# A change to a kernel

A Trainium2 kernel in raw Bass. Each change is traced through the code before it is run; then its result is given, and at the end why.

## The inputs

From the reference program:

~~~python
D_MODEL = 1024
BATCH = 1
SEQ = 256
DEPTH = 2
MLSTM_INNER = 2 * D_MODEL
MLSTM_HEADS = 4
MLSTM_HEAD_DIM = MLSTM_INNER // MLSTM_HEADS
MLSTM_CONV = 4
QKV_BLOCK = 4
MLSTM_CHUNK = 128
S5_GROUP = 16
S5_GROUPS = D_MODEL // S5_GROUP
S5_STATE = 64
S5_CHUNK = 128
DT_MIN = 0.001
DT_MAX = 0.1
D_FF = 2816
N_EXPERTS = 8
TOP_K = 2
N_EVEN = (DEPTH + 1) // 2
N_ODD = DEPTH // 2
DEEPNORM_ALPHA = (2 * DEPTH) ** 0.25
DEEPNORM_BETA = (8 * DEPTH) ** -0.25
LN_EPS = 1e-5
GRID_W = 64
CTX_LEN = 256
N_MIXERS = 3
EPS = 1e-6
ROPE_BASE = 10000.0
Q_BLOCK = 128
N_MOD = 6
MLA_HEADS = 8
MLA_NOPE = 128
MLA_ROPE = 64
MLA_V = 128
MLA_Q_RANK = 384
MLA_KV_RANK = 256
HG_HEADS = 8
HG_DK = D_MODEL // HG_HEADS
HG_DV = D_MODEL // HG_HEADS
HG_CHUNK = 64
DF_HEADS = 8
DF_DQK = D_MODEL // (2 * DF_HEADS)
DF_DV = 2 * DF_DQK
D_FF_2 = -(-(8 * D_MODEL) // (3 * 256)) * 256
N_MLA = (DEPTH + N_MIXERS - 1) // N_MIXERS
N_HG = (DEPTH + N_MIXERS - 2) // N_MIXERS
N_DF = DEPTH // N_MIXERS
def setup_inputs(seed=0):
    out = dict(first_inputs(seed))
    for name, value in second_inputs(seed + 1).items():
        if name != "x":
            out[name + "_2"] = value
    return out
def setup_inputs(seed=0):
    import zlib
    import numpy as np
    out = dict(_drawn_inputs(seed))
    spreads = {}
    factors = {'ada_b': 3.279,
     'ln_mix_g': 2.729,
     'ln_mix_b': 2.83,
     'ln_ffn_g': 2.924,
     'ln_ffn_b': 2.824,
     'mlstm_conv_b': 6.962,
     'mlstm_norm_w': 8.0,
     'mlstm_skip': 8.0,
     's5_lambda_re': 64.0,
     's5_lambda_im': 40.512,
     's5_b_re': 64.0,
     's5_b_im': 64.0,
     's5_c_re': 46.016,
     's5_c_im': 64.0,
     's5_log_dt': 55.424,
     's5_b_glu': 6.132,
     'norm1_w_2': 7.053,
     'norm2_w_2': 6.452,
     'mla_q_norm_w_2': 8.0,
     'mla_kv_norm_w_2': 8.0,
     'mla_qn_w_2': 8.0,
     'mla_qr_w_2': 8.0,
     'mla_kn_w_2': 8.0,
     'mla_kr_w_2': 8.0,
     'hg_o_norm_w_2': 27.082}
    for name, (base, spread) in spreads.items():
        noise = np.random.default_rng([zlib.crc32(name.encode()), seed]).standard_normal(out[name].shape)
        drawn = base * np.exp(spread * noise) if base else spread * noise
        out[name] = jnp.asarray(drawn.astype(out[name].dtype))
    for name, factor in factors.items():
        out[name] = (out[name] * factor).astype(out[name].dtype)
    return out
~~~

## The kernel

This version passes the check below. Parts that the changes do not touch are left out, as marked.

~~~python
from contextlib import ExitStack
import numpy as np
import concourse.bass as bass
from concourse import mybir
P = 128
F32 = mybir.dt.float32
ALU = mybir.AluOpType
ACT = mybir.ActivationFunctionType
AX = mybir.AxisListType
D = 1024
T = 256
DC = D // P
# ... lines 13 to 30 left out
AH = 8
# ... lines 32 to 44 left out
def shape_constants():
    p = np.arange(P)
    parts = {}
    def put(name, a):
        full = np.zeros((P, a.shape[1]), np.float32)
# ... lines 50 to 59 left out
    put("before", np.tile((np.arange(NE)[None] < np.arange(NE)[:, None]).reshape(1, -1), (P, 1)))
# ... lines 61 to 162 left out
def build_program(nc, w, const, out):
    _, cols = shape_constants()
    tile_of, job_of = reserve(TILES), reserve(JOBS)
    with ExitStack() as ctx:
        signals = {}
        def S(name):
            if name not in signals:
                signals[name] = ctx.enter_context(nc.semaphore(name))
            return signals[name]
# ... lines 172 to 196 left out
        ident, ones = c_("ident"), c_("ones")
# ... lines 198 to 206 left out
        def wait_free(pe, j, it=None, per=0):
            if it is not None or j // NB > 0:
                pe.wait_ge(bank_out[j % NB], val(j // NB, it, per // NB))
        def wait_full(eng, j, it=None, per=0):
            eng.wait_ge(bank_full[j % NB], val(j // NB + 1, it, per // NB))
        def full(ins, j):
            ins.then_inc(bank_full[j % NB], 1)
        def out_of(ins, j):
            ins.then_inc(bank_out[j % NB], 1)
        def wait_out(eng, j, it=None, per=0):
            eng.wait_ge(bank_out[j % NB], val(j // NB + 1, it, per // NB))
        def bank(j):
            return psum[:, j % NB, :]
# ... lines 220 to 304 left out
        xtok = zs.rearrange("p c t -> p (c t)")[:, 0:2 * D].rearrange("p (a d) -> p a d", a=2)
# ... lines 306 to 355 left out
        ye = sb("ye", [P, D], work)
# ... lines 357 to 371 left out
        T2 = 2 * T
        a2 = sb("a2", [P, DC, T2], second)
        ctxT = sb("ctxT", [P, DC, T], second)
        norm_gain = sb("norm_gain", [P, DC, 2], second)
        halves = (xT, ctxT)
        work = ExitStack()
        qn = sb("qn", [P, AH, T2], work)
        qr = sb("qr", [P, AH, T2], work)
        kn = sb("kn", [P, AH, T2], work)
        vtok = sb("vtok", [P, 4, D], work)
        cq = sb("cq", [P, 3, T2], work)
        ckv = sb("ckv", [P, 2, T2], work)
        kr = sb("kr", [P, 1, T2], work)
        nstat = sb("nstat", [P, 2, T2], work)
        prob = sb("prob", [P, 2, 3, T2], work)
        smax = sb("smax", [P, 2, 16], work)
        work.close()
        nsq = prob[:, 0]
# ... lines 390 to 396 stand in the diff
        def item_at(kind, h):
            return MLA_ITEMS.index((kind, h, 1))
        def rope_bank(i):
            return psum[:, NB + i % 4, 0:T]
        def turned_rope(i):
            return kr[0:ROPE, 0, 0:T] if i == 0 else qr[0:ROPE, i - 1, 0:T]
# ... lines 403 to 405 left out
        def item_of(m):
            kind, h, n = MLA_ITEMS[m]
            rows = ROPE if kind in ("qr", "kr") else P
            weight = {"cq": "mla_q_norm_w_2", "ckv": "mla_kv_norm_w_2", "kr": "mla_kr_w_2", "qn": "mla_qn_w_2",
                      "qr": "mla_qr_w_2", "kn": "mla_kn_w_2"}[kind]
# ... lines 411 to 413 left out
        hid2 = sb("hid2", [P, FC, T2], work)
# ... lines 415 to 423 left out
        rms_sq_hg = x_rows.rearrange("p r t -> p (r t)").rearrange("p (c t) -> p c t", t=T2)
# ... lines 425 to 451 left out
        lf = sb("lf", [P, 2, AH, T2], work)
        kf = sb("kf", [P, 2, AH, T2], work)
        itok = sb("itok", [P, 4, D], work)
# ... lines 455 to 460 left out
        ek = ctxT
# ... lines 462 to 470 left out
        def att_blocks(g, cross):
            s, t = (1, 0) if cross else (0, 0)
            at = s * AH * T2 + 2 * g * T2 + T + t
            return span(lf, at, [[T2, 2], [(-1 if cross else 1) * AH * T2 + P, 2], [1, P]])
# ... lines 475 to 485 left out
        hid3 = ctxT[:, 0:4].rearrange("p (b a) t -> p b a t", a=2)
        sil3 = ctxT[:, 4:8].rearrange("p (b a) t -> p b a t", a=2)
# ... lines 488 to 492 left out
        out_tok = ework2.rearrange("p k h t -> p (k h t)")[:, 0:2 * D].rearrange("p (a d) -> p a d", a=2)
        block = ctx.enter_context(nc.Block())
        @block.sync
        def _(sp):
            def load(t, width, shape, src, it=None, per=0):
                if it is not None or t >= RING:
                    sp.wait_ge(tile_begun, val(t - RING + 2, it, per))
# ... lines 500 to 502 left out
                sp.dma_start(dst, src).then_inc(loaded[t % RING], 16)
# ... lines 504 to 506 left out
            def load_rows(t, mat, k0, it=None, per=0):
                src = mat[bass.ds(k0, 2 * P)].rearrange("(c p) n -> p c n", p=P)
                load(t, 2 * D, [("p (c n) -> p c n", dict(c=2))], src, it, per)
            def ada(t0, mat, n0, tiles):
                def body(it, j):
                    s = step_of(it, j // 2, 3)
                    load_cols(t0 + j, mat, s * BANK + n0, BANK, k0=4 * (j % 2), kc=4, it=it, per=6)
                for j in range(6):
                    body(None, j)
                if tiles // 6 >= 2:
                    with sp.Fori(1, tiles // 6) as it:
# ... lines 518 to 521 left out
            def ffn(t0, gate, up, down, steps=FSTEPS):
                def pair(t, s, it):
                    e = s // FSTEPS if steps > FSTEPS else 0
                    for i, mat in enumerate((gate, up)):
                        rows = mat[bass.ds(e * D, D)] if steps > FSTEPS else mat
                        load_cols(t + i, rows, (s % FSTEPS) * 256, 256, it=it, per=6)
                pair(t0, 0, None)
                def body(it, j):
                    s = step_of(it, j, 2)
                    t = t0 + 2 + 3 * j
                    pair(t, s + 1, it)
                    load_rows(t + 2, down, s * 256, it=it, per=6)
                repeat(sp, steps - 1, 2, body)
                load_rows(t0 + 3 * steps - 1, down, (steps - 1) * 256)
            def stage_prep():
                sp.wait_ge(S("prow_zero"), 1)
                for dst, src in prow_dmas[0:FIRST_PARAMS]:
                    sp.dma_start(dst, src).then_inc(S("first_params_in"), 16)
            def stage_ada0():
                ada(tile_of["ada_a"], w["ada_w"][0], 0, 8)
            def stage_mlstm():
                t0 = tile_of["m_in"]
                for j in range(16):
                    load_cols(t0 + j, w["mlstm_w_in"][0], 256 * j, 256)
                    if j == 3:
                        for i, name in enumerate(("mlstm_wq", "mlstm_wk", "mlstm_wv")):
                            src = w[name][0].rearrange("(c n) i o -> (n i) c o", n=32)
                            sp.dma_start(qkv_small[:, i], src).then_inc(S("mlstm_small_in"), 16)
                        sp.dma_start(wgates[:], w["mlstm_w_gates"][0].rearrange("(c p) g -> p c g", p=P)
# ... lines 551 to 553 left out
                t0 = tile_of["m_out"]
                for j in range(8):
                    load_cols(t0 + j, w["mlstm_w_out"][0], 256 * (j % 4), 256, k0=8 * (j // 4))
# ... lines 557 to 559 left out
            def stage_s5():
                sp.dma_start(order_[:], const[:, cst.shape[1]:].rearrange("p (i s) -> p i s", i=2)
# ... lines 562 to 564 left out
                t0, glu = tile_of["glu"], w["s5_w_glu"][0]
                for j in range(4):
                    load_cols(t0 + 2 * j, glu, 256 * j, 256)
                    load_cols(t0 + 2 * j + 1, glu, D + 256 * j, 256)
            def stage_moe():
                w13, down = w["moe_w13"][0], w["moe_w2"][0]
                def gate_up_part(t, dst, q, i, g0, n):
                    e, c = chunk_at(q, g0)
                    src = w13[e, 2 * i * P:2 * (i + 1) * P].rearrange("(k p) (u n) -> p k u n", p=P, u=2)
                    for u in range(2):
                        sp.dma_start(dst[:, :, u, g0 * P:(g0 + n) * P], src[:, :, u, c * P:(c + n) * P]
                                     ).then_inc(loaded[t % RING], 16)
                for n, (kind, q, i) in enumerate(EXPERT_TILES):
# ... lines 578 to 581 left out
                        continue
                    sp.wait_ge(tile_begun, t - RING + 2)
                    dst = ring[:, t % RING].rearrange("p (k u n) -> p k u n", k=2, u=2)
                    if two_experts(q):
                        gate_up_part(t, dst, q, i, 0, 2)
# ... lines 587 to 595 stand in the diff
                load_cols(t + 2, mat, 512, 192)
                mat, t = w["mla_w_uq_2"][0], tile_of["mla_uq"]
                for i in range(3):
                    load_cols(t + i, mat, 576 * i, 576 if i < 2 else 384, kc=QR // P)
                mat, t = w["mla_w_ukv_2"][0], tile_of["mla_ukv"]
# ... lines 601 to 604 left out
            def stage_ffn2():
                t0 = tile_of["ffn2"]
                def body(it, j):
                    s = step_of(it, j, 3)
                    load_cols(t0 + 2 * j, w["ffn_w1_2"][0], s * 256, 256, it=it, per=6)
                    load_cols(t0 + 2 * j + 1, w["ffn_w3_2"][0], s * 256, 256, it=it, per=6)
                repeat(sp, FSTEPS, 3, body)
                for i in range(12):
                    k0 = 4 * (i % 6)
                    load_cols(t0 + 22 + i, w["ffn_w2_2"][0], 512 * (i // 6), 512, k0=k0, kc=min(4, FC - k0))
            def stage_hg():
                mat = w["hg_w_in_2"][0]
                for i in range(8):
                    load_cols(tile_of["hg_z"] + i, mat, D + 256 * i, 256)
                for i in range(4):
                    load_cols(tile_of["hg_q"] + i, mat, 256 * i, 256)
                for i in range(4):
                    load_cols(tile_of["hg_i"] + i, mat, 3 * D + 256 * i, 256)
                for i in range(4):
                    load_cols(tile_of["hg_g"] + i, mat, 4 * D + 256 * i, 256)
# ... lines 625 to 628 left out
            def stage_out():
                for g in range(4):
                    c, a = g // 2, g % 2
                    wait_out(sp, job_of["outT"] + g)
                    sp.dma_start(out[0][a * P:(a + 1) * P, c * BANK:(c + 1) * BANK], out_tok[:, a, c * BANK:(c + 1) * BANK]
                                 ).then_inc(S("out_written"), 16)
                sp.wait_ge(S("out_written"), 64)
# ... lines 636 to 647 left out
        def _(pe):
            def mm_pair(t, j, src, kc=DC, start=True, stop_=True, it=None, per_t=0, per_j=0, width=256, before=None):
# ... lines 650 to 661 left out
                full(last, j)
            def stats(j, src, n, width=T, rows=P):
                wait_free(pe, j)
                for k in range(n):
                    last = pe.matmul(bank(j)[0:rows, 0:width], ones[0:rows, 0:rows], src(k), start=k == 0, stop=k == n - 1)
                full(last, j)
            def turn(j, srcs, rows=P):
# ... lines 669 to 673 left out
                full(last, j)
            def ada_step(stage, s, n):
# ... lines 676 to 684 left out
                for k in range(DC):
# ... lines 686 to 688 left out
                    last = pe.matmul(psum[g:g + width, 6, :], held[:, k, at:at + width],
                                     ring[:, (t + k // 4) % RING, (k % 4) * BANK:(k % 4 + 1) * BANK],
                                     start=r == 0 and k < 4, stop=ends and k >= 4, skip_group_check=True)
# ... lines 692 to 702 left out
                last.then_inc(S("mods_full"), 1)
            def token_sums(j, src, n, ready):
                wait_free(pe, j)
                for c in range(DC):
                    ready(c)
# ... lines 708 to 719 stand in the diff
                    last = pe.matmul(bank(j)[:, a * P:(a + 1) * P], inverse_std[:, a:a + 1].broadcast_to([P, P]), ident,
                                     start=True, stop=True)
                full(last, j)
            def layer_norm(i, ready, between=None):
                j = job_of[f"ln{i}"]
                wait_free(pe, j)
                for c in range(DC):
                    if c % 2 == 0:
                        ready(c // 2)
                    last = pe.matmul(bank(j)[:, 0:T], ones, res[:, c], start=c == 0, stop=c == DC - 1)
                full(last, j)
                def squares_ready(c):
                    if c % 2 == 0:
                        pe.wait_ge(S("ln_sq_ready"), 4 * i + c // 2 + 1)
                token_sums(j + 1, lambda c: sqr[:, c], 2, squares_ready)
                if between is not None:
                    between()
                pe.wait_ge(S("ln_inverse_ready"), i + 1)
                spread_inverse(j + 3, 2)
            def ffn(name, steps, ready, before_last=None):
                hid = ffn_bufs[name][0]
                t0 = tile_of[name]
                mm_pair(t0, step_job(name, 0), lambda k: act_in[:, k], before=ready)
                mm_pair(t0 + 1, step_job(name, 0) + 1, lambda k: act_in[:, k])
                def down(t, i, last_step=False):
                    wait_tile(pe, t)
                    wait_out(pe, step_job(name, i) + 1)
                    for n in range(DC):
                        for k in range(2):
                            last = pe.matmul(psum[:, NB + n // 2, (n % 2) * T:(n % 2 + 1) * T],
                                             ring[:, t % RING, k * D + n * P:k * D + (n + 1) * P],
                                             hid[:, i % 2, k], start=i == 0 and k == 0 and n % 2 == 0,
                                             stop=last_step and k == 1,
                                             skip_group_check=True)
# ... lines 754 to 759 left out
                for i in range(steps - 1):
                    t, j = t0 + 2 + 3 * i, step_job(name, i + 1)
# ... lines 762 to 768 left out
                down(t0 + 3 * steps - 1, steps - 1, True)
# ... lines 770 to 784 left out
            def gate_weights():
                pe.wait_ge(S("lanes_ready"), 1)
                pe.wait_ge(S("mlstm_small_in"), 64)
                for o in range(4):
                    j = job_of["m_fold"] + o
                    wait_free(pe, j)
                    full(pe.matmul(bank(j)[:, 0:6 * IC * NH], lanes[:, o], wgates.rearrange("p c g -> p (c g)"),
                                   start=True, stop=True), j)
            def stage_mlstm():
# ... lines 794 to 800 left out
                pe.matmul(psum[:, GATES, 0:T], zeros[:], cst[:, 0:T], start=True, stop=False, skip_group_check=True)
                for c in range(IC):
# ... lines 803 to 807 left out
                    full(last, j)
                    if c % 4 == 3:
                        for src, i in ((xc, 0), (xm, 2)):
                            for k in range(c - 3, c + 1):
                                g = 32 * (k % 4)
                                last = pe.matmul(psum[g:g + 2 * NH, GATES, 0:T], gate_w[:, i // 2, k],
                                                 src[:, k, 4 * (i // 2):4 * (i // 2) + T],
                                                 start=False, stop=c == IC - 1 and i == 2, skip_group_check=True)
# ... lines 816 to 825 left out
                full(last, j)
                for g in range(8):
# ... lines 828 to 833 left out
                    full(last, j)
# ... lines 835 to 842 left out
                full(last, j)
                for h in range(NH):
                    j = job_of["m_rows"] + h
                    wait_free(pe, j)
                    full(pe.matmul(bank(j), ident[0:NH, h:h + 1].broadcast_to([NH, P]),
                                   gate_rows[0:NH, 5:7].rearrange("p a t -> p (a t)"), start=True, stop=True), j)
                def head_mean(h):
                    wait_out(pe, job_of["m_head"] + 4 * h + 3)
                    for k in range(HC):
                        last = pe.matmul(psum[:, MEAN, 0:T], ones, hT[:, h * HC + k], start=k == 0, stop=k == HC - 1)
                    last.then_inc(S("h_mean_full"), 1)
                def head_var(h):
                    pe.wait_ge(S("h_sq_ready"), h + 1)
                    for k in range(HC):
                        last = pe.matmul(psum[:, VAR, 0:T], ones, hsq[:, k], start=k == 0, stop=k == HC - 1)
                    last.then_inc(S("h_var_full"), 1)
                wait_out(pe, job_of["m_qk"] + IC - 1)
                for h in range(NH):
# ... lines 861 to 866 left out
                    full(last, j)
# ... lines 868 to 873 left out
                    for g in range(2):
# ... lines 875 to 880 left out
                        full(last, j + 2 + g)
# ... lines 882 to 886 left out
                for half in range(2):
                    pe.wait_ge(S("h_out_ready"), 2 * half + 2)
                    for g in range(4):
# ... lines 890 to 893 left out
                        for n in range(2):
                            for k in range(8):
                                last = pe.matmul(bank(j)[:, n * T:(n + 1) * T],
                                                 ring[:, t % RING, k * 256 + n * P:k * 256 + (n + 1) * P],
                                                 hT[:, 8 * half + k], start=half == 0 and n == 0 and k == 0,
                                                 stop=half == 1 and k == 7, skip_group_check=True)
                                if n == 0 and k == 0:
                                    last.then_inc(tile_begun, 1)
                        if half == 1:
                            full(last, j)
                        elif g == 1:
                            head_var(NH - 1)
                layer_norm(0, lambda g: wait_out(pe, job_of["m_out"] + g))
            def stage_ffn0():
# ... lines 908 to 918 left out
                layer_norm(1, lambda g: pe.wait_ge(S("ln_sum_ready"), g + 1), lambda: ada_step("c", 0, 2))
                ada_step("c", 1, 2)
            def stage_s5():
# ... lines 922 to 960 left out
                def glu_part(i, k0, k1):
# ... lines 962 to 965 left out
                    for n in range(2):
                        for k in range(k0, k1):
                            if i == 0 and n == 0 or k == DC - 1:
                                pe.wait_ge(S("gelu_ready"), k + 1)
                            last = pe.matmul(bank(j)[:, n * T:(n + 1) * T], ring[:, t % RING, k * 256 + n * P:k * 256 + (n + 1) * P],
                                             gT[:, k], start=n == 0 and k == 0, stop=k == DC - 1, skip_group_check=True)
                            if n == 0 and k == (DC - 1 if i else 0):
                                last.then_inc(tile_begun, 1)
                    if k1 == DC:
                        full(last, j)
# ... lines 976 to 983 left out
                layer_norm(2, lambda g: pe.wait_ge(S("ln_sum_ready"), 4 + g + 1))
            def stage_moe():
# ... lines 986 to 993 left out
                full(last, j)
# ... lines 995 to 1003 left out
                for a, lhs in ((0, ones), (1, earlier)):
                    pe.matmul(bank(j)[:, NE:2 * NE], lhs, chosen[:, a], start=a == 0, stop=a == 1)
                for a in range(2):
                    last = pe.matmul(bank(j)[:, 2 * NE:3 * NE], ones, chosen[:, a], start=a == 0, stop=a == 1)
                full(last, j)
# ... lines 1009 to 1029 left out
                def few_tokens():
                    gather_tokens()
                    def gate_up(t, q, i):
                        wait_tile(pe, t)
                        tile = ring[:, t % RING].rearrange("p (k u n) -> p k u n", k=2, u=2)
                        for r in range(3):
                            for k in range(2):
                                for g in range(4):
                                    at = chunk_at(q, g)[0] * SLOTS + 32 * r
                                    last = pe.matmul(psum[32 * g:32 * g + 32, r, 0:2 * P].rearrange("p (u n) -> p u n", u=2),
                                                     xe[:, 2 * i + k, at:at + 32], tile[:, k, :, g * P:(g + 1) * P],
                                                     start=i == 0 and k == 0, stop=i == 3 and k == 1, skip_group_check=True)
# ... lines 1042 to 1050 left out
                    def down(t, q, i):
                        wait_tile(pe, t)
                        pe.wait_ge(S("moe_hidden_turned"), q + 1)
                        for g in (2 * i, 2 * i + 1):
# ... lines 1055 to 1057 left out
                            for r in range(3):
                                for b in range(4):
                                    a = (g % 2) * D + b * T
                                    last = pe.matmul(psum[32 * b:32 * b + 32, DOWN + r // 2, (r % 2) * T:(r % 2 + 1) * T],
                                                     q_hidT[:, q % 2, r, 32 * g:32 * g + 32], ring[:, t % RING, a:a + T],
                                                     start=c == 0 and r != 1, stop=c == FC - 1, skip_group_check=True)
# ... lines 1064 to 1091 left out
                    for r in range(3):
                        for n in range(2):
                            for b in range(4):
                                rows = slice(32 * b, 32 * b + 32)
                                last = pe.matmul(psum[:, NB + b, n * T:(n + 1) * T], y_quarters[rows, r, n * P:(n + 1) * P],
                                                 last_scatter[rows, r], start=r == 0 and n == 0, stop=r == 2,
                                                 skip_group_check=True)
                    last.then_inc(S("last_spread"), 1)
                def all_tokens():
# ... lines 1101 to 1112 left out
                    for b in range(4):
                        pe.matmul(psum[:, NB + b, :], zeros[:], cst[:, 0:BANK],
                                  start=True, stop=False, skip_group_check=True)
                    for n, (kind, q, i) in enumerate(EXPERT_TILES):
                        t = tile_of["moe"] + n
                        wait_tile(pe, t)
                        if kind == "gate_up":
# ... lines 1120 to 1122 left out
                            for k in range(2):
                                for u in range(2):
                                    for g in range(4):
                                        last = pe.matmul(psum[:, g, u * T:(u + 1) * T], tile[:, k, u, g * P:(g + 1) * P],
                                                         act_in[:, 2 * i + k], start=i == 0 and k == 0 and u == 0,
                                                         stop=i == 3 and k == 1, skip_group_check=True)
# ... lines 1129 to 1132 left out
                        else:
                            pe.wait_ge(S("all_hidden"), q + 1)
                            for k in range(2):
                                for m in range(DC):
                                    last = pe.matmul(psum[:, NB + m // 2, (m % 2) * T:(m % 2 + 1) * T],
                                                     ring[:, t % RING, k * D + m * P:k * D + (m + 1) * P],
                                                     all_hid[:, q % 2, 2 * i + k], start=False, stop=False,
                                                     skip_group_check=True)
# ... lines 1141 to 1145 left out
                with pe.If(is_crowded != 0):
                    all_tokens()
                with pe.Else():
                    few_tokens()
                pe.wait_ge(S("ctx_in"), 16)
# ... lines 1151 to 1157 stand in the diff
                    if before is not None:
                        before(k)
                    at = k * width + col0
                    last = pe.matmul(bank(j)[0:rows], ring[:, t % RING, at:at + rows], src(k), start=k == 0, stop=k == kc - 1)
                    if first and k == 0:
                        last.then_inc(tile_begun, 1)
                full(last, j)
            def rms2(i, src, n=4, between=None):
# ... lines 1166 to 1172 stand in the diff
                spread_inverse(j + 2, n)
            def both_ready(i):
                def wait(k):
                    pe.wait_ge(S("a2_lat_ready"), 8 * i + k + 1)
                    pe.wait_ge(S("a2_ctx_ready"), 8 * i + k + 1)
                return wait
            def stage_mla():
                rms2(0, rms_sq)
                for key in MLA_SEQ:
                    kind, m, c = key
                    if kind == "R":
                        pe.wait_ge(S("item_normed"), (item_at("qr", m - 1) if m else item_at("kr", 0)) + 1)
                        if m >= 5:
                            pe.wait_ge(S("rope_ready"), m - 3)
                        if m == 0:
                            wait_free(pe, mla_job[key])
                            full(pe.matmul(bank(mla_job[key])[0:ROPE, 0:T], c_("rotT")[0:ROPE], turned_rope(m),
# ... lines 1190 to 1195 left out
                    if kind == "V":
# ... lines 1197 to 1202 left out
                        full(last, j)
                        continue
                    name, h, n, rows, dst, weight, slots = item_of(m)
                    if kind == "S":
                        pe.wait_ge(S("nsq_ready"), m + 1)
                        stats(j, lambda k: nsq[0:rows, slots[k]], n, T2, rows)
# ... lines 1209 to 1216 left out
                    elif name in ("qn", "qr"):
# ... lines 1218 to 1222 left out
                        mm_wide(j, t, 192 * (h % 3) + (P if name == "qr" else 0), rows, lambda k: cq[:, k], 3,
# ... lines 1224 to 1232 left out
                for kind, h, k in ATTN_SEQ:
                    if kind == "S":
# ... lines 1235 to 1242 left out
                        spans = [(k * P, 0, T2, 0)] if k < 2 else [(T + a * P, T, T, a * T) for a in range(2)]
                        for q0, k0, n, at in spans:
                            pe.matmul(scores[:, at:at + n], qn[:, h, q0:q0 + P], kn[:, h, k0:k0 + n], start=True, stop=False)
                            last = pe.matmul(scores[:, at:at + n], qr[0:ROPE, h, q0:q0 + P], kr[0:ROPE, 0, k0:k0 + n],
                                             start=False, stop=True)
                        last.then_inc(S("scores_full"), 1)
                    elif kind == "T":
# ... lines 1250 to 1252 left out
                        for s in range(4):
                            last = pe.transpose(psum[:, P_TURNED, s * P:(s + 1) * P], prob[:, h % 2, k, s * P:(s + 1) * P], ident)
                        last.then_inc(S("probT_full"), 1)
                    else:
# ... lines 1257 to 1262 left out
                        for s in range(2):
                            last = pe.matmul(psum[:, HEAD_OUT, T:T2], vtok[:, 2 + s, h * P:(h + 1) * P], probTs[h % 2][:, 4 + s],
# ... lines 1265 to 1272 left out
            def stage_ffn2():
                rms2(1, rms_sq2)
                t0 = tile_of["ffn2"]
                def gate_up(n):
                    wait_tile(pe, t0 + n)
# ... lines 1278 to 1280 left out
                    operands = {1: (quarter[0, 0], lambda k: a2[:, k, 0:T]),
                                2: (quarter[0, 1], lambda k: a2[:, 4 + k, 0:T]),
                                3: (sums[3], lambda k: a2[:, 4 + k, T:T2]),
                                5: (sums[0], lambda k: x_sums[:, 0, k]),
                                6: (sums[1], lambda k: x_sums[:, 1, k]),
                                7: (sums[2], lambda k: a2[:, k, T:T2]),
# ... lines 1287 to 1303 left out
                def down(n):
                    half, kk = divmod(n - N_GATE_UP, 6)
                    wait_tile(pe, t0 + n)
# ... lines 1307 to 1309 left out
                    operands = {1: (quarter[0, 0], lambda g: hid2[:, 2 * g, 0:T]),
                                2: (quarter[0, 1], lambda g: hid2[:, 2 * g + 1, 0:T]),
                                3: (sums[3], lambda g: hid2[:, 2 * g + 1, T:T2]),
                                5: (sums[0], lambda g: hid2[:, 2 * g, T:T2]),
# ... lines 1314 to 1320 left out
                    for at, (q, m) in enumerate(order):
# ... lines 1322 to 1331 left out
                        for k in range(kp):
                            last = pe.matmul(product_bank(q, m), held[:, k, q], moving(2 * kk + k),
                                             start=kk == 0 and k == 0 and m in (1, 5, 3, 6), stop=kk == 5,
                                             skip_group_check=True)
# ... lines 1336 to 1346 left out
            def stage_hg():
# ... lines 1348 to 1443 left out
                for h in range(AH):
# ... lines 1445 to 1448 left out
                    for d in range(2):
                        last = pe.matmul(o, state[:, d, h, T:T + P], (qf, qb)[d][:, h], start=False, stop=d == 1,
                                         skip_group_check=True)
# ... lines 1452 to 1493 left out
        def _(act):
# ... lines 1495 to 1500 left out
            def layer_norm(i):
                for g in range(4):
                    act.wait_ge(S("ln_centred"), 4 * i + g + 1)
                    act.activation(sqr[:, 2 * g:2 * g + 2], res[:, 2 * g:2 * g + 2], ACT.Square).then_inc(S("ln_sq_ready"), 1)
                j = job_of[f"ln{i}"] + 2
                sums_out(j - 1, 2)
                root(j, inverse_std[:, 0:2], bank(j)[:, 0:2], D, ln_eps)
# ... lines 1508 to 1510 left out
            def silu_steps(name, steps, between=None, before_last=None):
# ... lines 1512 to 1520 left out
                if between is not None:
                    between()
# ... lines 1523 to 1537 left out
            def stage_mlstm():
# ... lines 1539 to 1578 left out
                layer_norm(0)
            def head_squares(h):
                act.wait_ge(S("h_centered"), h + 1)
                act.activation(hsq, hT[:, h * HC:(h + 1) * HC], ACT.Square).then_inc(S("h_sq_ready"), 1)
# ... lines 1583 to 1594 left out
            def stage_ffn0():
# ... lines 1596 to 1620 left out
                layer_norm(1)
            def stage_s5():
# ... lines 1623 to 1644 left out
                layer_norm(2)
            def stage_moe():
# ... lines 1647 to 1698 left out
                with act.If(is_crowded != 0):
                    all_tokens()
                with act.Else():
                    few_tokens()
                for g in range(4):
# ... lines 1704 to 1711 stand in the diff
                    for k in halves_in:
                        last = act.activation(dst[:, c, k * T:(k + 1) * T], halves[k][:, c], ACT.Square)
                    last.then_inc(S("rms_sq_ready"), 1)
                j = job_of[f"rms{i}"] + 1
                sums_out(j - 1, n)
                root(j, inverse_std[:, 0:n], bank(j)[:, 0:n], D, rms_eps)
            def rms2_ctx(i, m, shift):
                for c in range(DC):
                    act.wait_ge(S("a2_ctx_scaled"), 4 * i + c // 2 + 1)
                    act.activation(a2[:, c, T:T2], a2[:, c, T:T2], ACT.Identity, bias=mod[:, m, shift + c, 1:2],
                                   scale=norm_gain[:, c, 1:2]).then_inc(S("a2_ctx_ready"), 1)
            def stage_mla():
                rms2(0, rms_sq, lambda c: act.wait_ge(S("x2_ready"), c // 2 + 1), (0,))
# ... lines 1725 to 1732 left out
                for kind, m, c in MLA_SEQ:
# ... lines 1734 to 1739 left out
                    elif kind == "P":
# ... lines 1741 to 1747 left out
                        out_of(act.activation(nsq[0:rows, slots[c]], bank(j)[0:rows], ACT.Square), j)
# ... lines 1749 to 1752 left out
                for kind, h, k in ATTN_SEQ:
                    if kind == "S":
                        act.wait_ge(S("max_ready"), 3 * h + k + 1)
                        for a in range(1 if k < 2 else 2):
                            n = T2 if k < 2 else T
                            at = 2 * k + a
                            last = act.activation(prob[:, h % 2, k, a * n:(a + 1) * n], score_bank(h, k)[:, a * n:(a + 1) * n],
# ... lines 1760 to 1794 left out
            def stage_hg():
# ... lines 1796 to 1848 left out
                for i in range(4):
                    act.wait_ge(S("o_full"), i + 1)
                    act.activation(ework[:, 0, 2 * i:2 * i + 2], psum[:, NB + i].rearrange("p (h t) -> p h t", h=2), ACT.Square
# ... lines 1852 to 1873 left out
        def _(dve):
# ... lines 1875 to 1898 left out
            def layer_norm(i, l, which, signal):
                j = job_of[f"ln{i}"]
                wait_full(dve, j)
                mean = bank(j)[:, None, 0:T].broadcast_to([P, 2, T])
                for g in range(4):
                    pair = res[:, 2 * g:2 * g + 2]
                    dve.scalar_tensor_tensor(pair, mean, -1.0 / D, pair, ALU.mult, ALU.add).then_inc(S("ln_centred"), 1)
                out_of(dve.drain(), j)
                wait_out(dve, j + 2)
                dve.reciprocal(inverse_std[:, 0:2], inverse_std[:, 0:2]).then_inc(S("ln_inverse_ready"), 1)
                wait_full(dve, j + 3)
                rstd = bank(j + 3)[:, None, 0:T].broadcast_to([P, 2, T])
                for g in range(4):
                    pair = res[:, 2 * g:2 * g + 2]
                    last = dve.tensor_tensor(pair, pair, rstd, ALU.mult)
                    if g == 3:
                        out_of(last, j + 3)
                    dve.drain()
                    for c in range(2 * g, 2 * g + 2):
                        if signal is None:
                            last = dve.tensor_scalar(xT[:, c], res[:, c], col(f"ln_{which}_g{l}", c),
                                                     col(f"ln_{which}_b{l}", c), ALU.mult, ALU.add)
                        else:
                            dve.tensor_scalar(act_in[:, c], res[:, c], ln_affine[:, 0, c:c + 1], ln_affine[:, 1, c:c + 1],
                                              ALU.mult, ALU.add).then_inc(S(signal), 1)
                    if signal is None:
                        last.then_inc(S("x2_ready"), 1)
                if signal is not None and i != 1:
                    for c in range(DC):
                        dve.tensor_scalar(xT[:, c], res[:, c], ln_affine[:, 2, c:c + 1], ln_affine[:, 3, c:c + 1],
                                          ALU.mult, ALU.add)
                dve.drain()
# ... lines 1931 to 1946 left out
            def ffn_residual(m, name=None):
                for c in range(DC):
# ... lines 1949 to 1952 left out
                    if c % 2:
                        last.then_inc(S("ln_sum_ready"), 1)
# ... lines 1955 to 2106 left out
            def s5_parameters():
                dt, th, lam, mag, kk, sn, hs, den, ar, ai, kr, ki, cs, t1 = (sv[:, i] for i in range(14))
# ... lines 2109 to 2136 left out
                step(t1, li, li, ALU.mult)
                step(den, den, t1, ALU.add)
# ... lines 2139 to 2141 left out
                step(t1, ai, li, ALU.mult)
                step(kr, kr, t1, ALU.add)
                step(kr, kr, den, ALU.mult)
                step(ki, ai, lr, ALU.mult)
                step(t1, ar, li, ALU.mult)
                step(ki, ki, t1, ALU.subtract)
                step(ki, ki, den, ALU.mult)
                dve.nop().then_inc(S("s5_params_ready"), 1)
            def stage_ffn0():
# ... lines 2151 to 2157 left out
                layer_norm(1, 0, "ffn", "s5_u_ready")
            def stage_s5():
# ... lines 2160 to 2211 left out
                for i in range(4):
# ... lines 2213 to 2224 left out
                    last.then_inc(S("ln_sum_ready"), 1)
                layer_norm(2, 1, "mix", "moe_in_ready")
            def stage_moe():
# ... lines 2228 to 2274 left out
                def few_tokens():
# ... lines 2276 to 2286 left out
                    for q in range(QUADS):
# ... lines 2288 to 2291 left out
                        for e in ended_by(q - 2):
                            add(e)
                        if q == QUADS - 3:
                            dve.drain()
                            for c in range(DC):
# ... lines 2297 to 2303 stand in the diff
                        if c % 2:
                            last.then_inc(S("ln_sum_ready"), 1)
                def all_tokens():
                    dve.wait_ge(S("gateT_full"), 1)
                    dve.tensor_copy(gate8[0:NE], psum[0:NE, 0, 0:T]).then_inc(S("gate8_ready"), 1)
# ... lines 2309 to 2312 left out
                    dve.drain()
                    for q in range(QUADS):
                        dve.wait_ge(S("all_silu"), q + 1)
                        for g in range(4):
                            dve.tensor_tensor(all_sil[:, g], all_sil[:, g], gate_bc[:, chunk_at(q, g)[0]], ALU.mult)
                        dve.drain()
# ... lines 2319 to 2325 stand in the diff
                    all_tokens()
                with dve.Else():
                    few_tokens()
                layer_norm(3, 1, "ffn", None)
            def rms2(i, m, norm, shift, dst):
                gain = col(norm, 0, DC)[:, :, None].broadcast_to([P, DC, 2])
# ... lines 2332 to 2349 left out
            def stage_mla():
                rms2(0, 2, "norm1_w_20", 0, [a2[:, :, 0:T], a2[:, :, T:T2]])
# ... lines 2352 to 2379 left out
                def scale_rows(n):
# ... lines 2381 to 2386 left out
                    pr = prob[:, h % 2, k].rearrange("p (g s) -> p g s", g=g)
# ... lines 2388 to 2404 left out
            def stage_ffn2():
                rms2(1, 2, "norm2_w_20", 24, [a2[:, :, 0:T], a2[:, :, T:T2]])
                dve.wait_ge(S("a2_ctx_ready"), 12)
                dve.drain()
                x11, x12, x21, x22 = a2[:, 0:4, 0:T], a2[:, 0:4, T:T2], a2[:, 4:8, 0:T], a2[:, 4:8, T:T2]
# ... lines 2410 to 2434 left out
                def down_quads(half, q):
                    full, c, dst = 8 * half + 4 * q, 4 * half + 2 * q, quads[:, q]
# ... lines 2437 to 2442 left out
                    dve.wait_ge(S("down_full"), full + 2)
# ... lines 2444 to 2446 left out
                    dve.wait_ge(S("down_full"), full + 3)
# ... lines 2448 to 2452 left out
                    dve.wait_ge(S("down_full"), full + 4)
# ... lines 2454 to 2463 left out
            def stage_hg():
                rms2(2, 3, "norm1_w_21", 0, [a2[:, :, 0:T], a2[:, :, T:T2]])
                x11, x12, x21, x22 = a2[:, 0:4, 0:T], a2[:, 0:4, T:T2], a2[:, 4:8, 0:T], a2[:, 4:8, T:T2]
                t1, t2, t3, t4 = (z_x_sums[:, n] for n in range(4))
                dve.wait_ge(S("a2_ctx_ready"), 20)
                dve.drain()
                dve.tensor_tensor(t1, x12, x11, ALU.subtract).then_inc(S("x_sums_ready"), 1)
                dve.drain()
                dve.wait_ge(S("a2_ctx_ready"), 24)
                dve.tensor_tensor(t2, x22, t1, ALU.subtract).then_inc(S("x_sums_ready"), 1)
# ... lines 2474 to 2502 left out
                def past_products(d):
                    dve.drain().then_inc(S("forget_ready"), 1)
                    for h in range(AH):
                        x = lf[:, d, h, T:T2] if d else lf[:, d, h, T2 - 1:T - 1:-1]
# ... lines 2507 to 2787 left out
~~~

## The check

Each version is built for the chip and then run in the instruction-level simulator with its race detector on. The run must end, and the outputs must be finite and agree with the reference within bounds. A version can fail by a data race, a semaphore race, a deadlock, NaN or inf, wrong values, a read of memory that it has not written, or a refusal by the build. The simulator fills memory that was never written with NaN and refuses most reads of bytes that still belong to an earlier tile.

## Change 1, to the kernel above

~~~diff
--- before.py
+++ after.py
@@ -390,7 +390,7 @@
         rms_sq = qn
         probTs = [x.rearrange("p a t -> p (a t)")[:, 0:6 * T].rearrange("p (s t) -> p s t", t=T) for x in (cq, act_in)]
         oT = a2
-        ctx_tok = qr.rearrange("p h t -> p (h t)")[:, 0:2 * D].rearrange("p (a d) -> p a d", a=2)
+        ctx_tok = prob.rearrange("p i k t -> p (i k t)")[:, 0:2 * D].rearrange("p (a d) -> p a d", a=2)
         rope_tmp = prob[:, 1]
         mla_buf = {"cq": cq, "ckv": ckv, "kr": kr, "qn": qn, "qr": qr, "kn": kn}
         mla_job = {key: job_of["mla_seq"] + n for n, key in enumerate(key for key in MLA_SEQ if key[0] != "R" or key[1] == 0)}
@@ -587,9 +587,8 @@
                         gate_up_part(t, dst, q, i, 2, 2)
                     else:
                         gate_up_part(t, dst, q, i, 0, 4)
+                sp.dma_start(ctx_tok, w["ctx_2"][0].rearrange("(a p) d -> p a d", p=P)).then_inc(S("ctx_in"), 16)
             def stage_mla():
-                sp.wait_ge(S("experts_done"), 1)
-                sp.dma_start(ctx_tok, w["ctx_2"][0].rearrange("(a p) d -> p a d", p=P)).then_inc(S("ctx_in"), 16)
                 mat, t = w["mla_w_in_2"][0], tile_of["mla_in"]
                 load_cols(t, mat, 0, 256)
                 load_cols(t + 1, mat, 256, 256)
@@ -708,12 +707,20 @@
                     g = 32 * (c % 4)
                     last = pe.matmul(bank(j)[g:g + 32, 0:n * P], ones[:, 0:32], src(c), start=c < 4, stop=c >= 4)
                 full(last, j)
+                columns_of_sums(j, n)
+            def columns_of_sums(j, n):
                 wait_free(pe, j + 1)
                 wait_out(pe, j)
                 for a in range(n):
                     last = pe.matmul(bank(j + 1)[:, a:a + 1], part_sums[:, a * P:(a + 1) * P], c_("pick")[:, 0:1],
                                      start=True, stop=True)
                 full(last, j + 1)
+            def half_sums(j, src, t0, t1):
+                for c in range(DC):
+                    g = 32 * (c % 4)
+                    last = pe.matmul(bank(j)[g:g + 32, t0:t1], ones[:, 0:32], src(c), start=c < 4, stop=c >= 4,
+                                     skip_group_check=True)
+                return last
             def spread_inverse(j, n):
                 wait_free(pe, j)
                 for a in range(n):
@@ -1151,7 +1158,11 @@
                 for g in range(4):
                     turn(job_of["ctxT"] + g, [ctx_tok[:, a, (2 * g + d) * P:(2 * g + d + 1) * P]
                                               for d in range(2) for a in range(2)])
-                layer_norm(3, lambda g: pe.wait_ge(S("ln_sum_ready"), 8 + g + 1))
+                def context_sums():
+                    wait_free(pe, job_of["rms0"])
+                    pe.wait_ge(S("ctx_sq_ready"), 1)
+                    half_sums(job_of["rms0"], lambda c: rms_sq[:, c, T:T2], T, T2)
+                layer_norm(3, lambda g: pe.wait_ge(S("ln_sum_ready"), 8 + g + 1), between=context_sums)
             def mm_wide(j, t, col0, rows, src, kc, width, first, before=None):
                 wait_free(pe, j)
                 for k in range(kc):
@@ -1166,7 +1177,16 @@
                 j = job_of[f"rms{i}"]
                 def squares_ready(c):
                     pe.wait_ge(S("rms_sq_ready"), 8 * i + c + 1)
-                token_sums(j, lambda c: src[:, c], n, squares_ready)
+                if i:
+                    token_sums(j, lambda c: src[:, c], n, squares_ready)
+                else:
+                    for c in range(DC):
+                        squares_ready(c)
+                        g = 32 * (c % 4)
+                        last = pe.matmul(bank(j)[g:g + 32, 0:T], ones[:, 0:32], src[:, c, 0:T], start=c < 4, stop=c >= 4,
+                                         skip_group_check=True)
+                    full(last, j)
+                    columns_of_sums(j, n)
                 if between is not None:
                     between()
                 pe.wait_ge(S("rms_inverse_ready"), i + 1)
@@ -1704,8 +1724,8 @@
                     j = job_of["ctxT"] + g
                     wait_full(act, j)
                     out_of(act.activation(ctxT[:, 2 * g:2 * g + 2], bank(j).rearrange("p (a t) -> p a t", a=2), ACT.Copy), j)
+                act.activation(rms_sq[:, :, T:T2], ctxT[:], ACT.Square).then_inc(S("ctx_sq_ready"), 1)
                 layer_norm(3)
-                act.activation(rms_sq[:, :, T:T2], ctxT[:], ACT.Square)
             def rms2(i, dst, ready, halves_in, n=4):
                 for c in range(DC):
                     ready(c)
@@ -2297,7 +2317,6 @@
                                 dve.scalar_tensor_tensor(res[:, c], res[:, c], mod1[:, 1, 40 + c, 0:1], xT[:, c],
                                                          ALU.mult, ALU.add)
                     dve.wait_ge(S("last_spread"), 1)
-                    dve.drain().then_inc(S("experts_done"), 1)
                     for c in range(DC):
                         last = dve.scalar_tensor_tensor(res[:, c], psum[:, NB + c // 2, (c % 2) * T:(c % 2 + 1) * T],
                                                         mod1[:, 1, 40 + c, 0:1], res[:, c], ALU.mult, ALU.add)
@@ -2319,7 +2338,6 @@
                         dve.tensor_tensor(all_hid[:, q % 2], all_sil, psum[:, 0:4, T:2 * T], ALU.mult
                                           ).then_inc(S("all_hidden"), 1)
                     dve.wait_ge(S("all_summed"), 1)
-                    dve.drain().then_inc(S("experts_done"), 1)
                     ffn_residual(1)
                 is_crowded = dve.value_load(crowded[0:1, 0:1], min_val=0, max_val=1)
                 with dve.If(is_crowded != 0):
~~~

### Trace

1. The hunks in order.
 - `ctx_tok` becomes a view of `prob` instead of `qr` (2·D = 2048 fp32, 8 KiB per partition).
 - SP: the context DMA moves to the end of `stage_moe` and loses `sp.wait_ge(S("experts_done"), 1)`.
 - PE: `token_sums` is split into itself and `columns_of_sums`. New `half_sums` fills columns `t0:t1` of a bank.
 - PE, end of `stage_moe`: `context_sums` runs as `between` in `layer_norm(3)`, on bank `rms0`, behind the new semaphore `ctx_sq_ready`.
 - PE `rms2(0)`: sums only `src[:, c, 0:T]`, then columns.
 - ACT: `rms_sq[:, :, T:T2]` = Square of `ctxT[:]` moves from after `layer_norm(3)` to directly after the four `ctxT` copies, with `ctx_sq_ready` +1.
 - DVE: two `dve.drain().then_inc(S("experts_done"), 1)` are removed, one per branch.

2. Bounds of `ctx_tok`. `prob` is [P, 2, 3, 512], or 3072 fp32 flat; 2048 fit. The view covers `prob[:, 0]` (`nsq`, 1536 elements) and the first 512 of `prob[:, 1]` (`rope_tmp`). ACT writes `nsq` only for MLA items, from banks that PE fills after its `turn` of `ctx_tok`, and matmuls complete in program order. Thus the `nsq` write follows the last read of `ctx_tok`. PE itself waits `pe.wait_ge(S("ctx_in"), 16)`, the one DMA's full 16, before turning.

3. Is the early DMA landing on live MoE bytes? In the `work` stack before `prob` stand `qn` 16, `qr` 16, `kn` 16, `vtok` 16, `cq` 6, `ckv` 4, `kr` 2 and `nstat` 4 KiB, so `prob` begins 80 KiB in, where `qr` began 16 KiB in. The MoE buffers' full list is left out (`ye` at 4 KiB is printed). SP also stands behind the last expert tiles' `tile_begun` waits, so it is late in the stage. No printed line shows an overlap, and no finding is taken from here.

4. The removed waits. `experts_done` ordered DVE's work before the DMA, and hence before the turns. PE now reaches the turns after the branch alone. In `few_tokens` its last matmul increments `last_spread`, and the matmuls of that last loop write banks NB to NB+3. The turns write ring banks below NB, so DVE's residual reads of `psum[:, NB + c // 2, ...]` use other banks. In `all_tokens` DVE reads `psum[:, 0:4, T:2 * T]` and increments `all_hidden` on that instruction; PE waits `all_hidden` at q+1 before the down products, including the last q. That read is closed by the wait. All printed waits on `experts_done` are gone along with its increments, so nothing waits for ever.

5. The removed drain also sat before DVE's final `res` update. `res[:, c]` was written at q == QUADS-3; two more q rounds and `dve.wait_ge(S("last_spread"), 1)` lie between. The increments of those rounds are in omitted lines. The printed code does not show a hazard there.

6. PSUM of the split sums. Context half: c=0..3 start quadrants 0, 32, 64, 96 in columns 256:512; c=4..7 accumulate. That group is finished before `rms2(0)` starts columns 0:256 with `start=c < 4`. The Trainium skill's PSUM page says that such a start clears written bits over the whole bank × quadrant and leaves the data; the finished half is not accumulated again, so its sums stay. Then c=4..7 add to columns 0:256, whose bits c=0..3 set. `full(last, j)` comes once, after both halves, so bank counts agree with one job.

7. Could `context_sums` hang? `wait_free(pe, job_of["rms0"])` needs earlier users of that bank released. If the job directly follows the four `ln3` jobs with NB = 4, that user is `ln3` job j, and DVE's `out_of(dve.drain(), j)` comes right after centring, before its wait on `j + 2`. PE has issued j+1 and j+2 before `between`. ACT's Square stands ahead of its `layer_norm(3)`, needing only the turns. No cycle appears in these lines. `ctx_sq_ready` has one increment and one wait at 1.

8. Who orders the new Square's output? `rms_sq` is `qn`, at the front of the work area. PE reads it only after `pe.wait_ge(S("ctx_sq_ready"), 1)`; the latent half is covered by `rms_sq_ready`. Earlier PE uses of those bytes precede the turns that ACT waited for through `wait_full(act, j)`. Where `sqr` lies is left out, so an overlap with it cannot be judged.

9. Who orders the new Square's input? ACT runs four trips:
   `out_of(act.activation(ctxT[:, 2 * g:2 * g + 2], ...), j)`
   Trip 0 writes chunks 0-1, trip 1 writes 2-3, trip 2 writes 4-5, trip 3 writes 6-7. Each increments `bank_out`, but ACT waits on none of them. The next ACT instruction is
   `act.activation(rms_sq[:, :, T:T2], ctxT[:], ACT.Square)`,
   which reads all eight chunks. Between trip 3's write and this read stands no wait and no drain. The `wait_full` of trip 3 precedes its own copy and says nothing about that copy's completion.

10. Does issue order on ACT close it? The Trainium skill's VectorE page reports that pipeline flushing does not make a same-engine read-after-write safe, and names a ScalarE accumulator output read stale as the next op's `scale`; a semaphore or an intervening op removed it in those measurements. It gives no measurement for a plain ScalarE tensor read, but strict FIFO issue is no statement of visibility. The kernel treats the matter the same way on DVE: in `layer_norm`, `dve.drain()` stands between writing `pair` and reading it back.

11. Was the old place ordered? Formerly the Square followed `layer_norm(3)`. There ACT's squares increment `ln_sq_ready` after the copies, PE waits for that in `squares_ready`, fills j+1, and ACT's later steps use those PE banks. That round trip put the copies' completion behind ACT before the Square. The move removes precisely this trip. Trip 3's `ctxT[:, 6:8]`, written by the instruction immediately in front, is unordered with the read on every schedule, in both branches of the `If`.

12. Remaining operands. ACT reads and writes SBUF fp32 [P, 8, 256], which is legal. `half_sums` writes 32-row slices at quadrant starts with 256 columns, within one bank.

13. Weighing. The split PSUM sums, the bank counts and the printed removed waits hold. The fault met first is the back-to-back ACT write and read of `ctxT`, present on every run. The race detector is expected to report it as a read not ordered after its write. The uncertainty is whether the detector counts program order on ACT as enough. The forecast is a data race on `ctxT`.

Verdict before the run: it fails with a data race (chance of passing: 27 in 100).

### Result

The version failed with a data race.

~~~text
RaceCondition: Single-core race (core 0)
READ(ctxT) without proper synchronization with prior op WRITE(ctxT) which is Activation instruction #493, but this READ is only synchronized with Activation instructions through #492.
Prior Instruction I-20183 : ACT Activation wait:S[bank_full3]>=42 out=[dt.float32@ctxT_set:[[2048, 128], [1, 512]]] in=[dt.float32@psum_set+1536:[[4096, 128], [1, 512]], 0, 1, 0] func=ActivationFunctionType.Copy  update:S[bank_out3]++1
Current Instruction I-20190 : ACT Activation out=[dt.float32@qn_set+256:[[4096, 128], [512, 8], [1, 256]]] in=[dt.float32@ctxT_set:[[2048, 128], [1, 2048]], 0, 1, 0] func=ActivationFunctionType.Square  update:S[ctx_sq_ready]++1
~~~

## Trying a fix

Steps 9 and 11 found this fault. The prior op is trip 3's Copy into `ctxT[:, 6:8]`, ACT instruction #493, with `bank_full3` at 42; the Square, I-20190, is synchronized through #492 only. A repair must wait for `bank_out3`, which #493 itself increments.

~~~diff
--- before.py
+++ after.py
@@ -1725,4 +1725,5 @@
                     wait_full(act, j)
                     out_of(act.activation(ctxT[:, 2 * g:2 * g + 2], bank(j).rearrange("p (a t) -> p a t", a=2), ACT.Copy), j)
+                wait_out(act, job_of["ctxT"] + 3)
                 act.activation(rms_sq[:, :, T:T2], ctxT[:], ACT.Square).then_inc(S("ctx_sq_ready"), 1)
                 layer_norm(3)
~~~

The wait counts trip 3's own increment, so the Square follows the last copy as well as the earlier ones. It needs only work already issued, so it adds no cycle. The next fill of that bank waits for the same count, so its later release cannot race with this wait. What remains is a hidden conflict of the early context DMA, or of `qn`, with buffers whose lines are left out, or values of the split sum. A pass is the likelier result. Chance of passing: 84 in 100.

The patched version passed the check.

The patched version passed, which confirms the missing wait; it was not run on a chip. The patch cures the fault and gives up no part of the change. The try's cause misreads the message: `ctxT_set` has no offset and its input is `psum_set+1536`, so #493 is trip 0's copy, from bank 3. "must wait for `bank_out3`" is false too: trip 3 lies three jobs later, and the passing patch waits on `bank_out2`.

## Why change 1 failed

A read needs an earlier write by the same engine to be synchronized; that is the checker's rule, from the message. No copy from trip 0 on was synchronized with the Square. The patched line waits for the last copy's own increment, and ACT is FIFO, so the earlier copies are covered: a real ordering.

In the passing kernel the Square stood after `layer_norm(3)`, whose round trip through PE likely ordered the copies; `sums_out` and `root` are left out.

The Trainium skill's VectorE page agrees for DVE and for a ScalarE accumulator output read as the next `scale`. The page adds that AWS's compiler treats a same-engine read-after-write as needing a semaphore. The unpatched version was not run on a chip, so what this read would return there is not shown.

The trace in hindsight. The forecast was right. Step 9 decided it; step 11 rightly names the round trip that the move removed, resting in part on the left-out `sums_out` and `root`. Step 13 calls the fault met first "the back-to-back ACT write and read"; the reported write is trip 0's, with trips 1 to 3 standing between it and the read. Trip 3 is the adjacent one, and the message does not name it. The doubt in step 13, whether ACT program order suffices, is settled for the checker: it does not. Steps 3, 5 and 8 rested on left-out lines, and step 7 on an assumed job order; the patched version passed with that code unchanged. No second fault was named.

To carry over. When an instruction is moved closer to writes of its input by the same engine, check that something still orders the last of those writes before the read. A wait on that write's own semaphore does so, and so does a wait that follows from it through another engine. The old place may have been ordered only by such a round trip, which the move can take away.
